# A change to a kernel

A Trainium2 kernel in Tile. Each change is traced through the code before it is run; then its result is given, and at the end why.

## The inputs

From the reference program:

~~~python
D_MODEL = 1024
BATCH = 1
SEQ = 512
DEPTH = 1
CHUNK = 64
N_MIXERS = 3
N_LAYERS_A = len(range(0, DEPTH, N_MIXERS))
N_LAYERS_B = len(range(1, DEPTH, N_MIXERS))
N_LAYERS_C = len(range(2, DEPTH, N_MIXERS))
RMS_EPS = 1e-6
D_FF = 4 * D_MODEL
CONV_W = 4
GDN_DK = 128
GDN_DV = 128
GDN_HEADS = D_MODEL // GDN_DK
GDN_QK = GDN_HEADS * GDN_DK
GDN_V = GDN_HEADS * GDN_DV
GDN_CONV_CH = 2 * GDN_QK + GDN_V
GDN_IN = GDN_CONV_CH + GDN_V + 2 * GDN_HEADS
S5_GROUP = 16
S5_GROUPS = D_MODEL // S5_GROUP
S5_STATE = 64
M2_INNER = 2 * D_MODEL
M2_HEAD_DIM = 64
M2_HEADS = M2_INNER // M2_HEAD_DIM
M2_GROUPS = 8
M2_HPG = M2_HEADS // M2_GROUPS
M2_STATE = 128
M2_BC = M2_GROUPS * M2_STATE
M2_CONV_CH = M2_INNER + 2 * M2_BC
M2_IN = M2_INNER + M2_CONV_CH + M2_HEADS
HEAD_DIM = 64
CONV_HEADS = 4
ATTN_HEADS = 8
SGU_HEADS = 4
CONV_W_2 = CONV_HEADS * HEAD_DIM
ATTN_W = ATTN_HEADS * HEAD_DIM
SGU_W = SGU_HEADS * HEAD_DIM
D_MIX = CONV_W_2 + ATTN_W + SGU_W
CONV_WIDTH = 3
def setup_inputs(seed=0):
    out = dict(first_inputs(seed))
    for name, value in second_inputs(seed + 1).items():
        if name != "x":
            out[name + "_2"] = value
    return out
def setup_inputs(seed=0):
    import zlib
    import numpy as np
    out = dict(_drawn_inputs(seed))
    spreads = {}
    factors = {'norm_mlp_g': 2.73,
     'gdn_o_norm_g': 3.709,
     'q_norm_g_2': 5.472,
     'k_norm_g_2': 7.43,
     'sgu_norm_g_2': 6.456,
     'sgu_b_2': 4.743,
     'norm3_g_2': 35.703}
    for name, (base, spread) in spreads.items():
        noise = np.random.default_rng([zlib.crc32(name.encode()), seed]).standard_normal(out[name].shape)
        drawn = base * np.exp(spread * noise) if base else spread * noise
        out[name] = __import__('jax').numpy.asarray(drawn.astype(out[name].dtype))
    for name, factor in factors.items():
        out[name] = (out[name] * factor).astype(out[name].dtype)
    return out
~~~

## The kernel

This version passes the check below. Parts that the changes do not touch are left out, as marked.

~~~python
from contextlib import ExitStack
import concourse.bass as bass
import concourse.tile as tile
from concourse import mybir
from concourse._compat import with_exitstack
F32 = mybir.dt.float32
R = mybir.dt.float32r
BF16 = mybir.dt.bfloat16
AF = mybir.ActivationFunctionType
ALU = mybir.AluOpType
MUL, ADD, SUB, MAX, MIN = ALU.mult, ALU.add, ALU.subtract, ALU.max, ALU.min
P = 128
T = 512
KD = 8
NH = 8
NC = 4
STEP = 655
MM = 213
TR = 107
US = 6
UM = 5
UK = 3
WR = 2
PACE = 2800
OD = 4500
RD = 2000
HD = 4500
GD = 5500
R0 = 2500
R1 = 7500
RO = 4000
PL = 5
SQ = 2500
OQ = 8000
LAG = 2
MD = 1800
MS = 4000
WARM = 5
_SP = [
    ("g1", 8), ("conv", 96), ("go", 1), ("gm", 8), ("gf", 8), ("ga", 8), ("conv2", 6),
    ("qg", 1), ("kg", 1), ("g2", 8), ("g3", 8), ("alog", 8), ("dtb", 8),
]
# ... lines 43 to 46 left out
NSP = _n
class Mix:
    def __init__(self):
        self.now = 0
        self.sides = []
        self.filler = None
    def add(self, gen, delay=0):
        self.sides.append([self.now + delay, len(self.sides), gen])
    def _step(self, s):
        try:
            cost, delay = next(s[2])
        except StopIteration:
            self.sides.remove(s)
            return
        self.now += cost
        s[0] = self.now + delay
    def tick(self, cost):
        self.now += cost
        while self.sides:
            s = min(self.sides, key=lambda s: s[0])
            if s[0] > self.now:
                return
            self._step(s)
    def wait(self):
        s = min(self.sides, key=lambda s: s[0])
        if s[0] > self.now + 200 and self.filler is not None:
            cost = next(self.filler, None)
            if cost is not None:
                self.now += cost
                return
            self.filler = None
        self.now = max(self.now, s[0])
        self._step(s)
    def drain(self):
        while self.sides:
            self.wait()
class Big:
    def __init__(self, pool, name, dt):
        self.pool, self.name, self.dt, self.t = pool, name, dt, [None, None]
    def half(self, i):
        if self.t[i] is None:
            self.t[i] = self.pool.tile([P, 4, T], self.dt, tag="b", name=self.name)
        return self.t[i]
    def __getitem__(self, k):
        return self.half(k // 4)[:, k % 4]
    def chunks(self, k):
        return self[k].rearrange("p (c i) -> p c i", c=NC)
    def group(self, hg, c):
        return self.half(hg)[:, :, c * P:(c + 1) * P]
@with_exitstack
def tile_gdn_then_mix(ctx: ExitStack, tc: tile.TileContext, A: dict, out: bass.AP):
# ... lines 98 to 100 left out
    cst = ctx.enter_context(tc.tile_pool(name="cst", bufs=1))
    wp = ctx.enter_context(tc.tile_pool(name="wp", bufs=2))
    bp = ctx.enter_context(tc.tile_pool(name="bp", bufs=17))
    kp = ctx.enter_context(tc.tile_pool(name="kp", bufs=3))
    up = ctx.enter_context(tc.tile_pool(name="up", bufs=4))
    sp = ctx.enter_context(tc.tile_pool(name="sp", bufs=2))
    psm = ctx.enter_context(tc.tile_pool(name="psm", bufs=2, space=bass.MemoryType.PSUM))
    psg = ctx.enter_context(tc.tile_pool(name="psg", bufs=6, space=bass.MemoryType.PSUM))
    dr = ctx.enter_context(tc.tile_pool(name="dr", bufs=1, space=bass.MemoryType.DRAM))
    mix = Mix()
    def big(name, dt=F32):
        return Big(bp, name, dt)
    def k4(name, dt=F32, shape=(P, 2 * T)):
        return kp.tile(list(shape), dt, tag="k4", name=name)
    def um(name, shape=(P, T)):
        return up.tile(list(shape), F32, tag="um", name=name, bufs=UM)
    def us(name, shape=(P, T)):
        return up.tile(list(shape), F32, tag="us", name=name, bufs=US)
    def uk(name, shape=(P, T)):
        return up.tile(list(shape), F32, tag="uk", name=name, bufs=UK)
    def st(name, shape):
        return sp.tile(list(shape), F32, tag=name, name=name)
    def pmm(shape=(P, T), name="mm"):
        return psm.tile(list(shape), F32, tag="mm", name=name)
    def pg(shape=(P, 4, P), name="pg"):
        return psg.tile(list(shape), F32, tag="g", name=name)
    def f(ap):
        return ap.bitcast(F32)
    def split(src, H, L, scale=1.0, eng=v, pin=False):
        i = s.activation(out=H, in_=src, func=AF.Copy, scale=scale)
        if pin:
            tc.keep_in_program_order(i)
        if isinstance(scale, float):
            eng.tensor_tensor(out=L, in0=src, in1=f(H), op=SUB)
        else:
            v.scalar_tensor_tensor(out=L, in0=src, scalar=scale, in1=f(H), op0=MUL, op1=SUB)
    stores = []
    def wunit(ap, eng=v):
        n = ap.shape[1]
        raw = wp.tile([P, 1024], F32, tag="wr", name="wr", bufs=WR)
        nc.sync.dma_start(out=raw[:, :n], in_=ap)
        while stores:
            nc.sync.dma_start(**stores.pop(0))
        H = wp.tile([P, 1024], R, tag="wh", name="wh")
        L = wp.tile([P, 1024], R, tag="wl", name="wl")
        s.copy(H[:, :n], raw[:, :n])
        eng.tensor_tensor(out=L[:, :n], in0=raw[:, :n], in1=f(H[:, :n]), op=SUB)
        return H, L
    def stream(aps):
        w = wunit(aps[0])
        for ap in aps[1:] + [None]:
            nxt = wunit(ap) if ap is not None else None
            yield w
            w = nxt
    def mm3(ps, wH, wL, xH, xL, first, last):
        pe.matmul(ps, lhsT=wH, rhs=xH, start=first, stop=False)
        pe.matmul(ps, lhsT=wH, rhs=xL, start=False, stop=False)
        pe.matmul(ps, lhsT=wL, rhs=xH, start=False, stop=last)
    def proj(w_ap, xH, xL, order=range(KD), eng=v, ps=None):
        H, L = w_ap if isinstance(w_ap, tuple) else wunit(w_ap, eng)
        ps = pmm() if ps is None else ps
        for i, k in enumerate(order):
            o = slice(k * P, (k + 1) * P)
            mm3(ps, H[:, o], L[:, o], xH[k], xL[k], i == 0, i == KD - 1)
            if i < KD - 1:
                mix.tick(STEP)
        mix.now += STEP
        return ps
    def rsqrt(alloc, m, shape, pin=False):
        y0 = alloc("rs_y", shape)
        ln = s.activation(out=y0, in_=m, func=AF.Ln)
        if pin:
            tc.keep_in_program_order(ln)
        s.activation(out=y0, in_=y0, func=AF.Exp, scale=-0.5)
        t = alloc("rs_t", shape)
        v.tensor_tensor(out=t, in0=y0, in1=y0, op=MUL)
        v.scalar_tensor_tensor(out=t, in0=t, scalar=-0.5, in1=m, op0=MUL, op1=MUL)
        v.scalar_tensor_tensor(out=t, in0=t, scalar=1.5, in1=y0, op0=ADD, op1=MUL)
        return t
    def table(name):
        tc.keep_in_program_order(nc.scalar.preload_act_table_set(name))
    def sq_acc(acc, src, first, scale=1.0, eng=g, pin=False):
        t = acc if first else um("sq")
        i = s.activation(out=t, in_=src, func=AF.Square, scale=scale)
        if pin:
            tc.keep_in_program_order(i)
        if not first:
            eng.tensor_tensor(out=acc, in0=acc, in1=t, op=ADD)
    def row_sums(acc):
        ps = pg((P, NC), "prow")
        for c in range(NC):
            pe.matmul(ps[:, c:c + 1], lhsT=acc[:, c * P:(c + 1) * P], rhs=ones[:, 0:1], start=True, stop=True)
        return ps
    def mean_eps(acc):
        m = st("mn", (P, NC))
        v.tensor_scalar(out=m, in0=row_sums(acc), scalar1=1.0 / 1024, scalar2=1e-6, op0=MUL, op1=ADD)
        return m
    def spread(col):
        ps = pg((P, T), "pspread")
        for c in range(NC):
            pe.matmul(ps[:, c * P:(c + 1) * P], lhsT=col[:, c:c + 1].to_broadcast([P, P]), rhs=ident, start=True, stop=True)
        return ps
    def row_form(ps, lhs, rhs):
        for c in range(NC):
            pe.matmul(ps[32 * c:32 * c + 32], lhsT=lhs(c), rhs=rhs(c), start=True, stop=True)
        return ps
    def mean_rows(acc):
        m = us("m", (P, P))
        ps = row_form(pg((P, P), "prow"), lambda c: ones, lambda c: acc[:, c * P:(c + 1) * P])
        v.tensor_scalar(out=m, in0=ps, scalar1=1.0 / 1024, scalar2=1e-6, op0=MUL, op1=ADD)
        return m
    def over_rows(dst, t, name):
        d = dr.tile([NC, P], F32, name=name)
        nc.sync.dma_start(out=d, in_=t[0:P:32])
        over(dst.rearrange("p (c i) -> p c i", c=NC), d)
    def store(ps, n, name):
        t = sp.tile([n, P], F32, tag="row", name="row", bufs=1)
        s.copy(t, ps)
        d = dr.tile([n, P], F32, name=name)
        nc.sync.dma_start(out=d, in_=t)
        return d
    def over(dst, d):
        n = dst.shape[0]
        nc.sync.dma_start(out=dst, in_=d.unsqueeze(0).to_broadcast([n] + list(d.shape)))
    ones = cst.tile([P, 32], F32, name="ones")
    ident = cst.tile([P, P], F32, name="ident")
    tri = cst.tile([P, P], F32, name="tri")
    prm = cst.tile([P, NSP], F32, name="prm")
    v.memset(ones, 1.0)
    table("natural_log_exp_and_others")
    def par(name, j=0, n=1):
        o, _ = _OFF[name]
        return prm[:, o + j:o + j + n]
    def raw_half(raw, ap, i):
        nc.sync.dma_start(out=raw[:, 512 * i:512 * i + 512], in_=ap[:, 512 * i:512 * i + 512])
    x = big("x")
    cs = A["cst"]
    w0 = [[wp.tile([P, 1024], dt, tag=tag, name=tag, bufs=n) for dt, tag, n in ((F32, "wr", WR), (R, "wh", 2), (R, "wl", 2))] for _ in range(2)]
    wab = us("wab", (P, KD, 32))
    def load_x(k):
        nc.sync.dma_start(out=x[k], in_=A["xT"][:, k])
    def load_w(w, i):
        o = slice(512 * i, 512 * i + 512)
        nc.sync.dma_start(out=w0[w][0][:, o], in_=A["wqkv"][(8, 0)[w]][:, o])
# ... lines 245 to 259 left out
    xH, xL = big("xH", R), big("xL", R)
    pab, pk0, pq0, pss = pg((P, T), "pab0"), pg((P, T), "mm"), pg((P, T), "mm"), pg((P, T), "pss0")
    sq = [(um if k < 4 else us)("sq") for k in range(KD)]
    def first(k, w):
        o = slice(k * P, (k + 1) * P)
        mm3((pk0, pq0)[w], w0[w][1][:, o], w0[w][2][:, o], xH[k], xL[k], k == 0, k == KD - 1)
    def first_ab(half):
        for j in range(4):
            k = 4 * half + j
            pe.matmul(pab[32 * j:32 * j + 32], lhsT=wab[:, k], rhs=x[k], start=half == 0, stop=half == 1)
    def first_sq(half):
        for j in range(4):
            pe.matmul(pss[32 * j:32 * j + 32], lhsT=ones, rhs=sq[4 * half + j], start=half == 0, stop=half == 1)
    def square(k):
        if k in (1, 3, 5):
            i = v.tensor_tensor(out=sq[k], in0=x[k], in1=x[k], op=MUL)
        else:
            i = s.activation(out=sq[k], in_=x[k], func=AF.Square)
        tc.keep_in_program_order(i)
    def split_w(w, i):
        o = slice(512 * i, 512 * i + 512)
        r_, H, L = w0[w]
        split(r_[:, o], H[:, o], L[:, o], pin=True)
# ... lines 283 to 305 left out
    sel = cst.tile([P, 32], F32, name="sel")
    v.tensor_reduce(out=sel, in_=ident.rearrange("p (j m) -> p m j", j=4), op=ADD, axis=mybir.AxisListType.X)
    first(4, 1)
    units = stream([A["wqkv"][i] for h in range(1, NH) for i in (8 + h, h)] + [A["wgate"][h] for h in range(NH)] + [A["wqkv"][16 + h] for h in range(NH)])
# ... lines 310 to 314 left out
    r1 = cst.tile([P, NC], F32, name="r1")
# ... lines 316 to 324 left out
    cw = cst.tile([P, 16, 4], F32, name="cw")
    g.tensor_scalar(out=cw.rearrange("p a b -> p (a b)"), in0=par("conv", 0, 64), scalar1=0.5, scalar2=None, op0=MUL)
    gt = cst.tile([P, NC, NH], F32, name="gt")
    beta = cst.tile([P, NC, NH], F32, name="beta")
    ngt = cst.tile([P, NC, NH], F32, name="ngt")
    ea = cst.tile([P, NH], F32, name="ea")
    s.activation(out=ea, in_=par("alog", 0, NH), func=AF.Exp)
    gate_rows = []
    def gates():
# ... lines 334 to 344 left out
        v.tensor_scalar(out=a0, in0=a0, scalar1=-1.0, scalar2=None, op0=MUL)
        v.tensor_tensor(out=gt, in0=a0, in1=ea.unsqueeze(1).to_broadcast([P, NC, NH]), op=MUL)
        v.tensor_scalar(out=beta, in0=beta, scalar1=1.0, scalar2=None, op0=ADD)
        v.reciprocal(out=beta, in_=beta)
        yield 100, GD
        pn = pg((P, NC, NH), "pn")
        pc = pg((NC * NH, P), "pc")
        pe.matmul(pc, lhsT=gt.rearrange("p c h -> p (c h)"), rhs=tri, start=True, stop=True)
        gate_rows.append(store(pc, NC * NH, "cum_d").rearrange("(c h) i -> h c i", h=NH))
        pe.matmul(pn, lhsT=tri, rhs=gt.rearrange("p c h -> p (c h)"), start=True, stop=True)
        v.tensor_scalar(out=ngt, in0=pn, scalar1=-1.0, scalar2=None, op0=MUL)
    kg, qg, kd, QK, N = big("kg"), big("qg"), big("kd"), big("QK"), big("N")
    Nd = bp.tile([P, 32, 32], F32, tag="b", name="Nd")
    ssk = cst.tile([P, NH, NC], F32, name="ssk")
    ssq = cst.tile([P, NH, NC], F32, name="ssq")
    sj = cst.tile([P, NH, NC], F32, name="sj")
    cd = cst.tile([P, NH, NC], F32, name="cd")
    def conv(ps, w):
        t = um("t")
        v.tensor_tensor(out=t, in0=ps, in1=r1B, op=MUL)
        u = um("u")
        s.activation(out=u, in_=t, func=AF.Copy, scale=w(3))
        for d in (1, 2, 3):
            v.scalar_tensor_tensor(out=u[:, d:], in0=t[:, :T - d], scalar=w(3 - d), in1=u[:, d:], op0=MUL, op1=ADD)
        return t, u
    def conv_silu(ps, m, dst):
        th, u = conv(ps, lambda d: cw[:, m, d:d + 1])
        s.activation(out=th, in_=u, func=AF.Tanh)
        v.scalar_tensor_tensor(out=dst, in0=th.rearrange("p (c i) -> p c i", c=NC), scalar=1.0,
                               in1=u.rearrange("p (c i) -> p c i", c=NC), op0=ADD, op1=MUL)
    def head(h, kq):
# ... lines 376 to 378 left out
        E = us("E", (P, NC, P))
        g.affine_select(out=E, in_=eg, pattern=[[0, NC], [1, P]], compare_op=ALU.is_ge, fill=-1e30, base=0, channel_multiplier=-1)
        s.activation(out=eg, in_=eg, func=AF.Exp)
        for c in range(NC):
            s.activation(out=E[:, c], in_=E[:, c], func=AF.Exp, bias=ngt[:, c, h:h + 1])
        g.tensor_copy(cd[:, h], eg[:, :, P - 1])
        yield 0, 200
        pk = pg(name="pk")
        for c in range(NC):
            pe.transpose(pk[:, c], kq[:, c, 0], ident)
        for c in range(NC):
            s.activation(out=st("jk", (P, P)), in_=pk[:, c], func=AF.Square, accum_out=ssk[:, h, c:c + 1])
        for c in range(NC):
            s.activation(out=kd.chunks(h)[:, c], in_=pk[:, c], func=AF.Copy, scale=E[:, c, P - 1:P])
        rk = st("rk", (P, NC))
        v.tensor_scalar(out=rk, in0=ssk[:, h], scalar1=1e-6, scalar2=None, op0=ADD)
        v.reciprocal(out=rk, in_=rk)
        v.tensor_tensor(out=sj[:, h], in0=rk, in1=beta[:, :, h], op=MUL)
        v.tensor_tensor(out=kg.chunks(h), in0=kq[:, :, 0], in1=eg, op=MUL)
        yield 4 * TR, 2600
        pq = pg(name="pq")
        for c in range(NC):
            pe.transpose(pq[:, c], kq[:, c, 1], ident)
        for c in range(NC):
            s.activation(out=st("jk", (P, P)), in_=pq[:, c], func=AF.Square, accum_out=ssq[:, h, c:c + 1])
        v.tensor_tensor(out=qg.chunks(h), in0=kq[:, :, 1], in1=eg, op=MUL)
        yield 4 * TR, 300
        for half in range(2):
            pM = pg((P, 2, 2, P), "pM")
            for cc in range(2):
                c = 2 * half + cc
                pe.matmul(pM[:, cc], lhsT=kq[:, c, 0], rhs=kq[:, c], start=True, stop=True)
            for cc in range(2):
                c = 2 * half + cc
                v.scalar_tensor_tensor(out=N.chunks(h)[:, c], in0=pM[:, cc, 0], scalar=sj[:, h, c:c + 1], in1=E[:, c], op0=MUL, op1=MUL)
            v.tensor_tensor(out=QK.chunks(h)[:, 2 * half:2 * half + 2], in0=pM[:, :, 1], in1=E[:, 2 * half:2 * half + 2], op=MUL)
            if not half:
                yield 4 * MM, 300
        for b in range(4):
            q = slice(32 * b, 32 * b + 32)
            (s.copy if h == 7 else g.tensor_copy)(Nd[q, 4 * h:4 * h + 4], N.chunks(h)[q, :, q])
        yield 4 * MM, 0
    ahead = [next(units)]
    def unit():
        ps = proj(ahead[0], xH, xL)
        ahead[0] = next(units, None)
        return ps
    kq = k4("kq", shape=(P, NC, 2, P))
# ... lines 427 to 430 left out
    mix.add(head(0, kq), 6500)
    for h in range(1, NH):
        kq = k4("kq", shape=(P, NC, 2, P))
        conv_silu(unit(), 8 + h, kq[:, :, 0])
# ... lines 435 to 439 left out
    G_d = dr.tile([NH, P, T], F32, name="G_d")
    def gate(h):
        ps = unit()
        z = um("z")
        G = um("G")
        if h < 2:
            v.scalar_tensor_tensor(out=z, in0=ps, scalar=0.5, in1=r1B, op0=MUL, op1=MUL)
            s.activation(out=G, in_=z, func=AF.Tanh)
            v.scalar_tensor_tensor(out=G, in0=G, scalar=1.0, in1=z, op0=ADD, op1=MUL)
        else:
            v.tensor_tensor(out=z, in0=ps, in1=r1B, op=MUL)
            s.activation(out=G, in_=z, func=AF.Silu)
        stores.append(dict(out=G_d[h], in_=G))
        mix.tick(0)
    gate(0)
    gate(1)
    mix.drain()
    sk = cst.tile([P, NH, NC], F32, name="sk")
    ske = st("a0", (P, NH, NC))
    v.tensor_scalar(out=ske, in0=ssk, scalar1=1e-6, scalar2=None, op0=ADD)
    table("natural_log_exp_and_others")
    rsk = rsqrt(st, ske, (P, NH, NC), True)
    v.tensor_tensor(out=sk, in0=ske, in1=rsk, op=MUL)
    table("silu_and_others")
    Z = k4("Z", shape=(P, 32, 32))
    Xd = k4("Xd", shape=(P, 32, 32))
    X = big("X")
# ... lines 467 to 479 left out
    V = big("V")
    made = [0, 0]
    def v_side(h, vT):
        pv = pg(name="pv")
        for c in range(NC):
            pe.transpose(pv[:, c], vT[:, c], ident)
        v.tensor_tensor(out=V.chunks(h), in0=pv, in1=sk[:, h].unsqueeze(2).to_broadcast([P, NC, P]), op=MUL)
        made[h // 4] += 1
        yield 4 * TR, 0
    def merge(hg):
        Xg = X.half(hg).rearrange("p h (c i) -> p (h c) i", c=NC)
        Ng = N.half(hg).rearrange("p h (c i) -> p (h c) i", c=NC)
        def quarter(a, b):
            return slice(32 * (2 * a + b), 32 * (2 * a + b) + 32)
# ... lines 494 to 497 left out
        Q = us("Q", (P, 16, 32))
# ... lines 499 to 534 left out
    pp_d = dr.tile([KD, P, T], F32, name="pp_d")
    def ple_load():
        pHL = bp.tile([P, 4, T], R, tag="b", name="pHL")
        for k in range(2):
            praw = us("praw")
            nc.sync.dma_start(out=praw, in_=A["pT"][:, k])
            split(praw, pHL[:, k], pHL[:, 2 + k])
        return pHL
    def ple(pHL):
        for m in range(KD):
            if m % 4 == 0:
                H, L = wunit(A["wple"][m // 4])
# ... lines 547 to 557 left out
    XD, XT = k4("XD", shape=(P, 32, 32)), k4("XT", shape=(P, 32, 32))
    def inverse_blocks():
        v.transpose(out=XT.rearrange("p t j -> p j t"), in_=Xd)
        v.transpose(out=XD.rearrange("p t i -> p i t"), in_=Xd.rearrange("p j i -> p i j"))
        for i in range(2):
            Xh = X.half(i).rearrange("p h (c i) -> p (h c) i", c=NC)
            for b in range(4):
                q = slice(32 * b, 32 * b + 32)
                put = g.tensor_copy if i else (s.copy, v.tensor_copy)[b % 2]
                j = put(Xh[q, :, q], XD[q, 16 * i:16 * i + 16])
                if i + b == 0:
                    tc.keep_in_program_order(j)
# ... lines 570 to 586 left out
    S = k4("S", shape=(P, NH, P))
    yH, yL = big("yH", R), big("yL", R)
    sso = cst.tile([P, NH, NC], F32, name="sso")
    sqe = cst.tile([P, NH, NC], F32, name="sqe")
# ... lines 591 to 611 left out
    def rec(hg):
# ... lines 613 to 616 left out
        for c in range(NC):
# ... lines 618 to 637 left out
            for j, h in h4:
                if c:
                    pe.matmul(po[:, j], lhsT=qg.chunks(h)[:, c], rhs=S[:, h], start=True, stop=False)
                pe.matmul(po[:, j], lhsT=QK.chunks(h)[:, c], rhs=y[:, j], start=not c, stop=True)
            if c < NC - 1:
                if c:
                    for j, h in h4:
                        v.scalar_tensor_tensor(out=S[:, h], in0=S[:, h], scalar=cd[:, h, c:c + 1], in1=pS[:, j], op0=MUL, op1=ADD)
                else:
                    s.copy(S[:, hs], pS)
            po_done.append(c)
            mix.add(rec_out(c, hg, po), 100)
            yield (12 if 0 < c < 3 else 8) * MM, 600 if c else 1200
    mix.add(rec(0), R0)
    mix.add(rec(1), R1)
    while len(po_done) < 2 * NC:
        mix.wait()
    h = big("h")
    for k in range(0, KD, 2):
        nc.sync.dma_start(out=h.half(k // 4)[:, k % 4:k % 4 + 2], in_=A["xT"][:, k:k + 2])
    xH, xL = big("x1H", R), big("x1L", R)
    acc = uk("acc")
    for cost in mix.filler or ():
        mix.now += cost
    mix.filler = None
    head2 = [(wunit(A["wo"][m]), pmm()) for m in range(2)]
    def out_half(m, i):
        (H, L), ps = head2[m]
        t = slice(256 * i, 256 * i + 256)
        for k in range(KD):
            o = slice(k * P, (k + 1) * P)
            mm3(ps[:, t], H[:, o], L[:, o], yH[k][:, t], yL[k][:, t], k == 0, k == KD - 1)
            mix.tick(STEP // 2)
    out_half(0, 0)
    out_half(1, 0)
    mix.drain()
    for m in range(KD):
        if m < 2:
            out_half(m, 1)
            ps = head2[m][1]
        else:
            ps = proj(A["wo"][m], yH, yL)
        v.tensor_tensor(out=h[m], in0=h[m], in1=ps, op=ADD)
        split(h[m], xH[m], xL[m], par("gm", m))
        sq_acc(acc, h[m], m == 0)
    rr_n = []
    def mlp(acc, xH, xL, w1, w2, final):
        def norm():
            m_ = mean_rows(acc)
            v.reciprocal(out=m_, in_=m_)
            over_rows(rr, m_, f"rr_d{len(rr_n)}")
            rr_n.append(0)
            yield 300, 0
        rr = uk("rr")
        mix.add(norm(), 8000)
        for half in range(2):
            fH = [big("fH", R) for _ in range(2)]
            fL = [big("fL", R) for _ in range(2)]
            for j in range(16):
                ps = proj(w1[16 * half + j], xH, xL)
                mix.tick(0)
                t = um("t")
                s.activation(out=t, in_=ps, func=AF.Relu)
                t2 = um("t2")
                v.tensor_tensor(out=t2, in0=t, in1=t, op=MUL)
                split(t2, fH[j // 8][j % 8], fL[j // 8][j % 8])
            for m in range(KD):
                ps = pmm()
                for q in range(2):
                    H, L = wunit(w2[4 * m + 2 * half + q])
                    for k in range(KD):
                        o = k * P
                        mm3(ps, H[:, o:o + P], L[:, o:o + P], fH[q][k], fL[q][k], q + k == 0, q + k == KD)
                mix.tick(16 * STEP)
                t = um("t3")
                v.tensor_tensor(out=t, in0=ps, in1=rr, op=MUL)
                (v if half else g).tensor_tensor(out=h[m], in0=h[m], in1=t, op=ADD)
                if half:
                    final(m)
    gfga = cst.tile([P, KD], F32, name="gfga")
    g.tensor_tensor(out=gfga, in0=par("gf", 0, KD), in1=par("ga", 0, KD), op=MUL)
    aA, aB = uk("aA"), uk("aB")
    uH, uL = big("uH", R), big("uL", R)
    def final1(m):
        e = v if m > 5 else g
        sq_acc(aA, h[m], m == 0, eng=e)
        sq_acc(aB, h[m], m == 0, scale=par("gf", m), eng=e)
        split(h[m], uH[m], uL[m], gfga[:, m:m + 1])
    mlp(acc, xH, xL, A["w1"], A["w2"], final1)
    rcB = uk("rcB")
    rfB = us("rfB")
    rct = cst.tile([P, NC], F32, name="rct")
    def norms():
        m1 = mean_rows(aA)
        ps = row_form(pg((P, P), "prow"), lambda c: ones, lambda c: aB[:, c * P:(c + 1) * P])
        W = us("W", (P, 4, P))
        rfr, m2, rcr = W[:, 0], W[:, 1], W[:, 2]
        v.tensor_copy(rfr, rsqrt(us, m1, (P, P)))
        v.tensor_tensor(out=m2, in0=ps, in1=rfr, op=MUL)
        v.scalar_tensor_tensor(out=m2, in0=m2, scalar=1.0 / 1024, in1=rfr, op0=MUL, op1=MUL)
        v.tensor_scalar(out=m2, in0=m2, scalar1=1e-6, scalar2=None, op0=ADD)
        v.tensor_tensor(out=rcr, in0=rfr, in1=rsqrt(us, m2, (P, P)), op=MUL)
        v.scalar_tensor_tensor(out=epsR, in0=m1, scalar=1e-6, in1=m2, op0=MUL, op1=MUL)
        over_rows(rcB, rcr, "rc_d")
        over_rows(rfB, rfr, "rf_d")
        yield
        ps = pg((P, P), "prc")
        pe.transpose(ps, rcr, ident)
        v.tensor_copy(rct, ps[:, 0:P:32])
        yield
    def scale_h():
        for m in range(KD):
            v.scalar_tensor_tensor(out=h[m], in0=h[m], scalar=par("gf", m), in1=rfB, op0=MUL, op1=MUL)
            yield 0, 3000
    sga, sgb = (bp.tile([P, 2048], F32, tag="b", name="sgc") for _ in range(2))
# ... lines 753 to 758 left out
    eye16, msk16 = cst.tile([P, P], BF16, name="eye16"), cst.tile([P, P], BF16, name="msk16")
    g.tensor_copy(eye16, ident)
    g.tensor_scalar(out=msk16, in0=tri, scalar1=-1e30, scalar2=None, op0=MUL)
    qg8 = cst.tile([P, 1], F32, name="qg8")
    g.tensor_scalar(out=qg8, in0=par("qg"), scalar1=0.125, scalar2=None, op0=MUL)
    g.tensor_tensor(out=wsT, in0=wsT, in1=tri.unsqueeze(1).to_broadcast([P, 4, P]), op=MUL)
    yH, yL = big("y2H", R), big("y2L", R)
    Vt = bp.tile([P, NC, T], F32, tag="b", name="Vt")
    cv = k4("cv", shape=(P, NC, 256))
    cu = k4("cu", shape=(P, 2, T))
    done = set()
    def token_major(units, n, kper, fin, hook=lambda u, i: None):
        pv = [pmm((P, n), "ptm") if n == T and c < 2 else pg((P, n), "ptm") for c in range(NC)]
        for u, ap in enumerate(units):
            H, L = wunit(ap)
            last = n == T and u == len(units) - 1
            for i in range(kper * NC):
                kk, c = (i % kper, i // kper) if last else (i // NC, (i + 2) % NC)
                k = u * kper + kk
                cs_ = slice(c * P, (c + 1) * P)
                o = slice(kk * n, kk * n + n)
                pe.matmul(pv[c], lhsT=uH[k][:, cs_], rhs=H[:, o], start=k == 0, stop=False)
                pe.matmul(pv[c], lhsT=uL[k][:, cs_], rhs=H[:, o], start=False, stop=False)
                pe.matmul(pv[c], lhsT=uH[k][:, cs_], rhs=L[:, o], start=False, stop=k == KD - 1)
                mix.tick(STEP * n // T)
                if k == KD - 1:
                    fin(c, pv[c])
                hook(u, i)
    def cv_done(c, ps):
        s.activation(out=cv[:, c], in_=ps, func=AF.Gelu, scale=rct[:, c:c + 1])
    def v_done(c, ps):
        if c % 2:
            s.activation(out=Vt[:, c], in_=ps, func=AF.Copy, scale=rct[:, c:c + 1])
        else:
            v.tensor_scalar(out=Vt[:, c], in0=ps, scalar1=rct[:, c:c + 1], scalar2=None, op0=MUL)
    def sgu():
# ... lines 795 to 798 left out
        v.tensor_scalar(out=vm, in0=vm, scalar1=1.0 / 64, scalar2=1e-6, op0=MUL, op1=ADD)
        vr = rsqrt(st, vm, (P, 16), True)
        g.tensor_tensor(out=vn.rearrange("p (a e) -> p a e", e=64), in0=cvf.rearrange("p (a e) -> p a e", e=64),
                        in1=vr.unsqueeze(2).to_broadcast([P, 16, 64]), op=MUL)
# ... lines 803 to 805 left out
        for pr in range(2):
            psv = pg(name="psv")
            for c in range(NC):
                for j in range(2):
                    hd = 2 * pr + j
                    pe.matmul(psv[64 * j:64 * j + 64, c], lhsT=vn4[:, c, 64 * hd:64 * hd + 64], rhs=wsT[:, hd], start=True, stop=True)
            t = us("t", (P, NC, P))
            v.tensor_tensor(out=t, in0=psv, in1=bB[:, pr].unsqueeze(1).to_broadcast([P, NC, P]), op=ADD)
            tf = t.rearrange("p c i -> p (c i)")
            g.tensor_tensor(out=tf, in0=tf, in1=cu[:, pr], op=MUL)
            split(tf, yH[6 + pr], yL[6 + pr])
            yield 8 * 112, 0
    def qk_norm(hp, qk, pcs):
        yield 0, SQ
        pss = pg((P, 2, P), "pss")
        for w in range(2):
            row_form(pss[:, w], lambda c: bd[:, 48:80], lambda c: qk[:, w, c * P:(c + 1) * P])
        mq = us("mq", (P, 2, P))
        v.scalar_tensor_tensor(out=mq, in0=pss, scalar=1.0 / 64, in1=epsR.unsqueeze(1).to_broadcast([P, 2, P]), op0=MUL, op1=ADD)
        rq = rsqrt(us, mq, (P, 2, P))
        d = dr.tile([NC, 2, 2, P], F32, name=f"rq_d{hp}")
        nc.sync.dma_start(out=d.rearrange("c e w i -> (c e) w i"), in_=rq[0:P:16])
        for e in range(2):
            for w in range(2):
                over(qk[64 * e:64 * e + 64, w].rearrange("p (c i) -> p c i", c=NC), d[:, e, w])
        yield 600, OQ
        for w in range(2):
            v.scalar_tensor_tensor(out=qk[:, w], in0=pcs[w], scalar=(qg8, par("kg"))[w], in1=qk[:, w], op0=MUL, op1=MUL)
        ready[hp] = (qk[:, 0], qk[:, 1])
        yield 0, 0
    banks = ((3,), (0, 2), (1,))
    ready, wTs = {}, {}
    def scores(hp, b2):
        q, k = ready[hp]
        if b2 == 0:
            wTs[hp] = [bp.tile([P, NC, T], F32, tag="b", name="wT") for _ in range(2)]
        pzs = [pg((P, T), "pz") for _ in range(2)]
        n = 0
        for qb in banks[b2]:
            w = (qb + 1) * P
            for e in range(2):
                rows = slice(64 * e, 64 * e + 64)
                pe.matmul(pzs[e][:, n:n + w], lhsT=q[rows, qb * P:qb * P + P], rhs=k[rows, 0:w], start=True, stop=False)
            for e in range(2):
                pe.matmul(pzs[e][:, n + w - P:n + w], lhsT=eye16, rhs=msk16, start=False, stop=True)
            n += w
        fly = []
        for e in range(2):
            pz = pzs[e][:, 0:n]
            a = us("a")[:, 0:n]
            s.activation(out=a, in_=pz, func=AF.Abs)
            s.activation(out=a, in_=a, func=AF.Exp, scale=-1.0)
            s.activation(out=a, in_=a, func=AF.Ln, bias=1.0)
            v.scalar_tensor_tensor(out=a, in0=pz, scalar=0.0, in1=a, op0=MAX, op1=ADD)
            v.tensor_tensor_scan(out=a[:, ::-1], data0=rst[b2 == 1][:, 0:n], data1=a[:, ::-1], initial=0.0, op0=MUL, op1=ADD)
            v.tensor_tensor(out=a, in0=pz, in1=a, op=SUB)
            s.activation(out=a, in_=a, func=AF.Exp)
            fly.append((hp, b2, e, a, n))
        return fly
    def weights(hp, b2, e, a, n):
        pt = pg(name="pwt")
        for j in range(n // P):
            pe.transpose(pt[:, j], a[:, j * P:(j + 1) * P], ident)
        j = 0
        for qb in banks[b2]:
            (s.copy if e else v.tensor_copy)(wTs[hp][e][:, 0:qb + 1, qb * P:(qb + 1) * P], pt[:, j:j + qb + 1])
            j += qb + 1
    def attn_out(hp):
        while "V" not in done:
            yield 0, 1000
        po = pg((P, T), "po2")
        for kb in range(NC):
            for e in range(2):
                hd = 2 * hp + e
                pe.matmul(po[64 * e:64 * e + 64, kb * P:], lhsT=Vt[:, kb, 64 * hd:64 * hd + 64],
                          rhs=wTs[hp][e][:, kb, kb * P:], start=kb == 0, stop=kb == NC - 1)
            if kb == 0:
                yield 8 * TR, 0
        s.copy(yH[2 + hp], po)
        v.tensor_tensor(out=yL[2 + hp], in0=po, in1=f(yH[2 + hp]), op=SUB)
        yield 8 * TR, 0
    def attend():
        seq = [(hp, b2, e) for hp in range(4) for b2 in range(3) for e in range(2)]
        fly = []
        for i in range(len(seq) + LAG):
            cost = 0
            if i < len(seq) and seq[i][2] == 0:
                hp, b2 = seq[i][:2]
                if b2 == 0:
                    while hp not in ready:
                        yield 0, 500
                    yield 0, RD
                fly += scores(*seq[i][:2])
                cost += fly[-1][-1] * 5 // 3
            if i >= LAG:
                w = fly.pop(0)
                weights(*w)
                cost += w[-1] * 5 // 6
                if w[1:3] == (2, 1):
                    mix.add(attn_out(w[0]), OD)
            yield cost, max(PACE - cost, 300)
    def conv_part(m):
        ps = proj(A["win2"][2 + 3 * m], uH, uL)
        mix.tick(0)
        t = um("tc")
        v.tensor_tensor(out=t, in0=ps, in1=rcB, op=MUL)
        g.tensor_tensor(out=t, in0=t, in1=rcB, op=MUL)
        ps = proj(A["win2"][3 + 3 * m], uH, uL)
        mix.tick(0)
        v.tensor_tensor(out=t, in0=ps, in1=t, op=MUL)
        y = um("yc")
        s.activation(out=y, in_=t, func=AF.Copy, scale=par("conv2", 3 * m + 2))
        for d in (1, 2):
            v.scalar_tensor_tensor(out=y[:, d:], in0=t[:, :T - d], scalar=par("conv2", 3 * m + 2 - d), in1=y[:, d:], op0=MUL, op1=ADD)
        g.tensor_tensor(out=y, in0=y, in1=rcB, op=MUL)
        ps = proj(A["win2"][4 + 3 * m], uH, uL)
        mix.tick(0)
        v.tensor_tensor(out=y, in0=ps, in1=y, op=MUL)
        split(y, yH[m], yL[m])
    def qk_pair(hp):
        qk = k4("qk", shape=(P, 2, T))
        pcs = []
        for w in range(2):
            ps = proj(A["win2"][8 + 2 * hp + w], uH, uL)
            pc = um("pc")
            s.copy(pc, ps)
            s.activation(out=qk[:, w], in_=ps, func=AF.Square)
            pcs.append(pc)
            mix.tick(0)
        mix.add(qk_norm(hp, qk, pcs), 0)
    nrm = norms()
    token_major([A["wcv"][i] for i in range(2)], 256, 4, cv_done, lambda u, i: next(nrm) if (u, i) in ((0, 10), (1, 11)) else None)
    for m in range(2):
        ps = proj(A["win2"][m], uH, uL)
        mix.tick(0)
        t = um("t")
        v.tensor_tensor(out=t, in0=ps, in1=rcB, op=MUL)
        s.activation(out=cu[:, m], in_=t, func=AF.Gelu)
    table("natural_log_exp_and_others")
    sg = sgu()
    mix.add(sg, next(sg)[1])
    mix.add(scale_h(), 0)
    mix.add(attend())
    qk_pair(0)
    qk_pair(1)
    token_major([A["wv"][i] for i in range(4)], 512, 2, v_done)
    done.add("V")
    qk_pair(2)
    qk_pair(3)
    conv_part(0)
    conv_part(1)
    mix.drain()
    xH, xL = big("x2H", R), big("x2L", R)
    acc = uk("acc")
    for m in range(KD):
        ps = proj(A["wo2"][m], yH, yL, (0, 1, 6, 7, 2, 3, 4, 5))
        v.tensor_tensor(out=h[m], in0=h[m], in1=ps, op=ADD)
        split(h[m], xH[m], xL[m], par("g2", m))
        sq_acc(acc, h[m], m == 0)
    a3 = uk("a3")
    uH, uL = big("vH", R), big("vL", R)
    def final2(m):
        sq_acc(a3, h[m], m == 0, eng=v if m > 5 else g)
        split(h[m], uH[m], uL[m], par("g3", m))
    mlp(acc, xH, xL, A["w3"], A["w4"], final2)
    r3 = uk("r3")
    def norm3():
        over_rows(r3, rsqrt(us, mean_rows(a3), (P, P)), "r3_d")
        yield 300, 0
    mix.add(norm3(), 3000)
    for m in range(KD):
# ... lines 977 to 979 left out
        def embed(cols, ps):
            v.tensor_tensor(out=t[:, cols], in0=ps, in1=r3[:, cols], op=MUL)
            s.activation(out=t[:, cols], in_=t[:, cols], func=AF.Sigmoid)
            v.tensor_tensor(out=t[:, cols], in0=t[:, cols], in1=pp[:, cols], op=MUL)
            v.tensor_tensor(out=t[:, cols], in0=t[:, cols], in1=h[m][:, cols], op=ADD)
            nc.sync.dma_start(out=out[:, m, cols], in_=t[:, cols])
        if m < KD - 1:
            ps = proj(A["wg"][m], uH, uL, ps=pg((P, T), "mm") if m < 2 else None)
            mix.tick(0)
            embed(slice(0, T), ps)
            continue
        H, L = wunit(A["wg"][m])
        for c in (slice(0, 256), slice(256, 512)):
            ps = pmm((P, 256), "mmh")
            for k in range(KD):
                o = slice(k * P, (k + 1) * P)
                mm3(ps, H[:, o], L[:, o], uH[k][:, c], uL[k][:, c], k == 0, k == KD - 1)
            embed(c, ps)
def prep(inputs):
    import numpy as np
    def a(n):
        return np.asarray(inputs[n])
    def fm(x):
        d = x.shape[1]
        return np.ascontiguousarray(x.T.reshape(d // P, P, -1).transpose(1, 0, 2))
    def wt(w, kg=KD):
        K, M = w.shape
        nk, nm = K // P, M // P
        t = w.reshape(nk // kg, kg, P, nm, P).transpose(3, 0, 2, 1, 4)
        return np.ascontiguousarray(t.reshape(nm * (nk // kg), P, kg * P))
    def col(x):
        return x.reshape(-1, P).T
    w_in = a("gdn_w_in")[0]
    wple = a("w_ple_proj_2")[0]
    A = {
# ... lines 1015 to 1019 left out
        "wab": np.ascontiguousarray(np.pad(w_in[:, 4096:].reshape(KD, P, 16).transpose(1, 0, 2), ((0, 0), (0, 0), (0, 16)))),
        "wo": wt(a("gdn_w_out")[0]),
        "w1": wt(a("mlp_w1")[0]),
        "w2": wt(a("mlp_w2")[0]),
        "wo2": wt(a("w_out_2")[0]),
        "w3": wt(a("w_ff1_2")[0]),
        "w4": wt(a("w_ff2_2")[0]),
        "wg": wt(a("w_ple_gate_2")[0]),
    }
    w2 = a("w_in_2")[0]
    ab, ac, ah, q, k, v, cu, cv = np.split(w2, list(np.cumsum([256, 256, 256, 512, 512, 512, 256])), axis=1)
    t = [cu]
    for m in range(2):
# ... lines 1033 to 1038 left out
    gv = np.tile(a("sgu_norm_g_2")[0], (P, 1))
# ... lines 1040 to 1046 left out
    prm = {
# ... lines 1048 to 1054 left out
        "qg": np.tile(a("q_norm_g_2")[0], 2)[:, None],
        "kg": np.tile(a("k_norm_g_2")[0], 2)[:, None],
        "g2": col(a("norm2_g_2")[0]),
        "g3": col(a("norm3_g_2")[0]),
        "alog": np.tile(a("gdn_a_log")[0], (P, 1)),
        "dtb": np.tile(a("gdn_dt_bias")[0], (P, 1)),
# ... lines 1061 to 1068 left out
def kernel(**inputs):
# ... lines 1070 to 1072 left out
    A = prep(inputs)
    nc = bacc.Bacc("TRN2", target_bir_lowering=False, num_devices=1)
    aps = {n: nc.dram_tensor(f"in_{n}", a.shape, mybir.dt.from_np(a.dtype), kind="ExternalInput").ap() for n, a in A.items()}
    out = nc.dram_tensor("out_0", (P, KD, T), F32, kind="ExternalOutput").ap()
# ... lines 1077 to 1082 left out
~~~

## The check

Each version is built for the chip and then run in the instruction-level simulator with its race detector on. The run must end, and the outputs must be finite and agree with the reference within bounds. A version can fail by a data race, a semaphore race, a deadlock, NaN or inf, wrong values, a read of memory that it has not written, or a refusal by the build. The simulator fills memory that was never written with NaN and refuses most reads of bytes that still belong to an earlier tile. Tile gives a tile its slot at its first write; tiles of one tag take their slots in the order in which the code first writes them, while other ready work may be reordered; a deadlock over slots is found when the kernel is built.

## Change 1, to the kernel above

~~~diff
--- before.py
+++ after.py
@@ -33,7 +33,8 @@
 SQ = 2500
 OQ = 8000
 LAG = 2
-MD = 1800
+GAP = 1800
+MD = 3500
 MS = 4000
 WARM = 5
 _SP = [
@@ -156,8 +157,18 @@
         pe.matmul(ps, lhsT=wH, rhs=xH, start=first, stop=False)
         pe.matmul(ps, lhsT=wH, rhs=xL, start=False, stop=False)
         pe.matmul(ps, lhsT=wL, rhs=xH, start=False, stop=last)
-    def proj(w_ap, xH, xL, order=range(KD), eng=v, ps=None):
-        H, L = w_ap if isinstance(w_ap, tuple) else wunit(w_ap, eng)
+    plan, asked = [], []
+    def ask():
+        while plan and len(asked) < 2:
+            key = plan.pop(0)
+            asked.append((key, wunit(A[key[0]][key[1]])))
+    def take(*key):
+        ask()
+        k, w = asked.pop(0)
+        assert k == key, (k, key)
+        return w
+    def proj(w_ap, xH, xL, order=range(KD), ps=None):
+        H, L = w_ap
         ps = pmm() if ps is None else ps
         for i, k in enumerate(order):
             o = slice(k * P, (k + 1) * P)
@@ -165,6 +176,7 @@
             if i < KD - 1:
                 mix.tick(STEP)
         mix.now += STEP
+        ask()
         return ps
     def rsqrt(alloc, m, shape, pin=False):
         y0 = alloc("rs_y", shape)
@@ -382,6 +394,8 @@
         for c in range(NC):
             s.activation(out=E[:, c], in_=E[:, c], func=AF.Exp, bias=ngt[:, c, h:h + 1])
         g.tensor_copy(cd[:, h], eg[:, :, P - 1])
+        while n_made:
+            diagonal(n_made.pop(), g.tensor_copy)
         yield 0, 200
         pk = pg(name="pk")
         for c in range(NC):
@@ -395,7 +409,7 @@
         v.reciprocal(out=rk, in_=rk)
         v.tensor_tensor(out=sj[:, h], in0=rk, in1=beta[:, :, h], op=MUL)
         v.tensor_tensor(out=kg.chunks(h), in0=kq[:, :, 0], in1=eg, op=MUL)
-        yield 4 * TR, 2600
+        yield 4 * TR, 3600
         pq = pg(name="pq")
         for c in range(NC):
             pe.transpose(pq[:, c], kq[:, c, 1], ident)
@@ -414,10 +428,15 @@
             v.tensor_tensor(out=QK.chunks(h)[:, 2 * half:2 * half + 2], in0=pM[:, :, 1], in1=E[:, 2 * half:2 * half + 2], op=MUL)
             if not half:
                 yield 4 * MM, 300
+        n_made.append(h)
+        while h == NH - 1 and n_made:
+            diagonal(n_made.pop(), s.copy)
+        yield 4 * MM, 0
+    n_made = []
+    def diagonal(h, put):
         for b in range(4):
             q = slice(32 * b, 32 * b + 32)
-            (s.copy if h == 7 else g.tensor_copy)(Nd[q, 4 * h:4 * h + 4], N.chunks(h)[q, :, q])
-        yield 4 * MM, 0
+            put(Nd[q, 4 * h:4 * h + 4], N.chunks(h)[q, :, q])
     ahead = [next(units)]
     def unit():
         ps = proj(ahead[0], xH, xL)
@@ -676,10 +695,20 @@
             out_half(m, 1)
             ps = head2[m][1]
         else:
-            ps = proj(A["wo"][m], yH, yL)
+            ps = proj(wunit(A["wo"][m]), yH, yL)
         v.tensor_tensor(out=h[m], in0=h[m], in1=ps, op=ADD)
         split(h[m], xH[m], xL[m], par("gm", m))
         sq_acc(acc, h[m], m == 0)
+    def mlp_plan(w1, w2):
+        for half in range(2):
+            plan.extend((w1, 16 * half + j) for j in range(16))
+            plan.extend((w2, 4 * m + 2 * half + q) for m in range(KD) for q in range(2))
+    mlp_plan("w1", "w2")
+    plan += [("wcv", 0), ("wcv", 1), ("win2", 0), ("win2", 1)] + [("win2", 8 + i) for i in range(4)]
+    plan += [("wv", i) for i in range(4)] + [("win2", 12 + i) for i in range(4)] + [("win2", 2 + i) for i in range(6)]
+    plan += [("wo2", m) for m in range(KD)]
+    mlp_plan("w3", "w4")
+    plan += [("wg", m) for m in range(KD)]
     rr_n = []
     def mlp(acc, xH, xL, w1, w2, final):
         def norm():
@@ -694,7 +723,7 @@
             fH = [big("fH", R) for _ in range(2)]
             fL = [big("fL", R) for _ in range(2)]
             for j in range(16):
-                ps = proj(w1[16 * half + j], xH, xL)
+                ps = proj(take(w1, 16 * half + j), xH, xL)
                 mix.tick(0)
                 t = um("t")
                 s.activation(out=t, in_=ps, func=AF.Relu)
@@ -704,10 +733,11 @@
             for m in range(KD):
                 ps = pmm()
                 for q in range(2):
-                    H, L = wunit(w2[4 * m + 2 * half + q])
+                    H, L = take(w2, 4 * m + 2 * half + q)
                     for k in range(KD):
                         o = k * P
                         mm3(ps, H[:, o:o + P], L[:, o:o + P], fH[q][k], fL[q][k], q + k == 0, q + k == KD)
+                    ask()
                 mix.tick(16 * STEP)
                 t = um("t3")
                 v.tensor_tensor(out=t, in0=ps, in1=rr, op=MUL)
@@ -723,7 +753,7 @@
         sq_acc(aA, h[m], m == 0, eng=e)
         sq_acc(aB, h[m], m == 0, scale=par("gf", m), eng=e)
         split(h[m], uH[m], uL[m], gfga[:, m:m + 1])
-    mlp(acc, xH, xL, A["w1"], A["w2"], final1)
+    mlp(acc, xH, xL, "w1", "w2", final1)
     rcB = uk("rcB")
     rfB = us("rfB")
     rct = cst.tile([P, NC], F32, name="rct")
@@ -769,8 +799,8 @@
     done = set()
     def token_major(units, n, kper, fin, hook=lambda u, i: None):
         pv = [pmm((P, n), "ptm") if n == T and c < 2 else pg((P, n), "ptm") for c in range(NC)]
-        for u, ap in enumerate(units):
-            H, L = wunit(ap)
+        for u, key in enumerate(units):
+            H, L = take(*key)
             last = n == T and u == len(units) - 1
             for i in range(kper * NC):
                 kk, c = (i % kper, i // kper) if last else (i // NC, (i + 2) % NC)
@@ -781,6 +811,8 @@
                 pe.matmul(pv[c], lhsT=uL[k][:, cs_], rhs=H[:, o], start=False, stop=False)
                 pe.matmul(pv[c], lhsT=uH[k][:, cs_], rhs=L[:, o], start=False, stop=k == KD - 1)
                 mix.tick(STEP * n // T)
+                if i == kper * NC - 1:
+                    ask()
                 if k == KD - 1:
                     fin(c, pv[c])
                 hook(u, i)
@@ -840,15 +872,18 @@
         if b2 == 0:
             wTs[hp] = [bp.tile([P, NC, T], F32, tag="b", name="wT") for _ in range(2)]
         pzs = [pg((P, T), "pz") for _ in range(2)]
+        ends = []
         n = 0
         for qb in banks[b2]:
             w = (qb + 1) * P
             for e in range(2):
                 rows = slice(64 * e, 64 * e + 64)
-                pe.matmul(pzs[e][:, n:n + w], lhsT=q[rows, qb * P:qb * P + P], rhs=k[rows, 0:w], start=True, stop=False)
+                pe.matmul(pzs[e][:, n:n + w], lhsT=q[rows, qb * P:qb * P + P], rhs=k[rows, 0:w], start=n == 0, stop=False)
+            n += w
+            ends.append(n)
+        for n_ in ends:
             for e in range(2):
-                pe.matmul(pzs[e][:, n + w - P:n + w], lhsT=eye16, rhs=msk16, start=False, stop=True)
-            n += w
+                pe.matmul(pzs[e][:, n_ - P:n_], lhsT=eye16, rhs=msk16, start=False, stop=n_ == n)
         fly = []
         for e in range(2):
             pz = pzs[e][:, 0:n]
@@ -896,21 +931,21 @@
                         yield 0, 500
                     yield 0, RD
                 fly += scores(*seq[i][:2])
-                cost += fly[-1][-1] * 5 // 3
+                yield fly[-1][-1] * 5 // 3, GAP
             if i >= LAG:
                 w = fly.pop(0)
                 weights(*w)
                 cost += w[-1] * 5 // 6
                 if w[1:3] == (2, 1):
                     mix.add(attn_out(w[0]), OD)
-            yield cost, max(PACE - cost, 300)
+            yield cost, max((PACE if seq[min(i, len(seq) - 1)][2] else PACE - GAP) - cost, 300)
     def conv_part(m):
-        ps = proj(A["win2"][2 + 3 * m], uH, uL)
+        ps = proj(take("win2", 2 + 3 * m), uH, uL)
         mix.tick(0)
         t = um("tc")
         v.tensor_tensor(out=t, in0=ps, in1=rcB, op=MUL)
         g.tensor_tensor(out=t, in0=t, in1=rcB, op=MUL)
-        ps = proj(A["win2"][3 + 3 * m], uH, uL)
+        ps = proj(take("win2", 3 + 3 * m), uH, uL)
         mix.tick(0)
         v.tensor_tensor(out=t, in0=ps, in1=t, op=MUL)
         y = um("yc")
@@ -918,7 +953,7 @@
         for d in (1, 2):
             v.scalar_tensor_tensor(out=y[:, d:], in0=t[:, :T - d], scalar=par("conv2", 3 * m + 2 - d), in1=y[:, d:], op0=MUL, op1=ADD)
         g.tensor_tensor(out=y, in0=y, in1=rcB, op=MUL)
-        ps = proj(A["win2"][4 + 3 * m], uH, uL)
+        ps = proj(take("win2", 4 + 3 * m), uH, uL)
         mix.tick(0)
         v.tensor_tensor(out=y, in0=ps, in1=y, op=MUL)
         split(y, yH[m], yL[m])
@@ -926,7 +961,7 @@
         qk = k4("qk", shape=(P, 2, T))
         pcs = []
         for w in range(2):
-            ps = proj(A["win2"][8 + 2 * hp + w], uH, uL)
+            ps = proj(take("win2", 8 + 2 * hp + w), uH, uL)
             pc = um("pc")
             s.copy(pc, ps)
             s.activation(out=qk[:, w], in_=ps, func=AF.Square)
@@ -934,9 +969,9 @@
             mix.tick(0)
         mix.add(qk_norm(hp, qk, pcs), 0)
     nrm = norms()
-    token_major([A["wcv"][i] for i in range(2)], 256, 4, cv_done, lambda u, i: next(nrm) if (u, i) in ((0, 10), (1, 11)) else None)
+    token_major([("wcv", i) for i in range(2)], 256, 4, cv_done, lambda u, i: next(nrm) if (u, i) in ((0, 10), (1, 11)) else None)
     for m in range(2):
-        ps = proj(A["win2"][m], uH, uL)
+        ps = proj(take("win2", m), uH, uL)
         mix.tick(0)
         t = um("t")
         v.tensor_tensor(out=t, in0=ps, in1=rcB, op=MUL)
@@ -948,7 +983,7 @@
     mix.add(attend())
     qk_pair(0)
     qk_pair(1)
-    token_major([A["wv"][i] for i in range(4)], 512, 2, v_done)
+    token_major([("wv", i) for i in range(4)], 512, 2, v_done)
     done.add("V")
     qk_pair(2)
     qk_pair(3)
@@ -958,7 +993,7 @@
     xH, xL = big("x2H", R), big("x2L", R)
     acc = uk("acc")
     for m in range(KD):
-        ps = proj(A["wo2"][m], yH, yL, (0, 1, 6, 7, 2, 3, 4, 5))
+        ps = proj(take("wo2", m), yH, yL, (0, 1, 6, 7, 2, 3, 4, 5))
         v.tensor_tensor(out=h[m], in0=h[m], in1=ps, op=ADD)
         split(h[m], xH[m], xL[m], par("g2", m))
         sq_acc(acc, h[m], m == 0)
@@ -967,7 +1002,7 @@
     def final2(m):
         sq_acc(a3, h[m], m == 0, eng=v if m > 5 else g)
         split(h[m], uH[m], uL[m], par("g3", m))
-    mlp(acc, xH, xL, A["w3"], A["w4"], final2)
+    mlp(acc, xH, xL, "w3", "w4", final2)
     r3 = uk("r3")
     def norm3():
         over_rows(r3, rsqrt(us, mean_rows(a3), (P, P)), "r3_d")
@@ -984,11 +1019,11 @@
             v.tensor_tensor(out=t[:, cols], in0=t[:, cols], in1=h[m][:, cols], op=ADD)
             nc.sync.dma_start(out=out[:, m, cols], in_=t[:, cols])
         if m < KD - 1:
-            ps = proj(A["wg"][m], uH, uL, ps=pg((P, T), "mm") if m < 2 else None)
+            ps = proj(take("wg", m), uH, uL, ps=pg((P, T), "mm") if m < 2 else None)
             mix.tick(0)
             embed(slice(0, T), ps)
             continue
-        H, L = wunit(A["wg"][m])
+        H, L = take("wg", m)
         for c in (slice(0, 256), slice(256, 512)):
             ps = pmm((P, 256), "mmh")
             for k in range(KD):
~~~

### Trace

1. Diff in order.
 - Constants: `GAP = 1800` is new; `MD` goes 1800 to 3500, and its use is not printed.
 - `plan`, `asked`, `ask`, `take`: weights are prefetched through tags `wr`, `wh`, `wl` (2 slots each). `proj` takes a pair only and calls `ask()` last.
 - `head`: the copy into `Nd` moves to `diagonal`, one head later. One delay goes 2600 to 3600.
 - `wo` calls `wunit` explicitly; `plan` is filled after it.
 - `mlp`, `token_major`, `conv_part`, `qk_pair`, `wo2`, `wg` use `take`.
 - `scores`: `start` and `stop` flags and the mask matmul order change in the `pz` banks.
 - `attend`: a new yield comes between `scores` and `weights`, affecting tags `us` and `g`.

2. Does the plan agree with the takes? `assert k == key` would stop the build otherwise.
 - mlp half 0 takes w1 0..15, then `4 * m + 2 * half + q`: 0,1,4,5,...,28,29. Half 1 takes w1 16..31, then 2,3,6,7,...,30,31. `mlp_plan` gives the same.
 - Next come wcv 0,1 and win2 0,1. `qk_pair(0)` and `qk_pair(1)` take 8..11; then wv 0..3; pairs 2 and 3 take 12..15.
 - `conv_part(0)` takes 2,3,4 and `conv_part(1)` takes 5,6,7. Then wo2 0..7, w3/w4, wg 0..7.
 - The plan lists exactly this, and the keys are tuples on both sides. No printed side generator calls `take`. The orders agree.

3. Do the two `wh` slots suffice?
 - First take: `ask` makes units 0 and 1, then unit 0 is popped and `asked` is [1]. Its eight `mm3` calls are emitted, then `ask()` makes unit 2 in unit 0's slot. All readers of unit 0 are already emitted.
 - Middle trip, unit u: `asked` is [u+1] while u is in use, and unit u+2 is made only after u's matmuls. In the w2 loop `ask()` stands after the k loop of each q. In `token_major` it stands at `i == kper * NC - 1`, after the last three matmuls.
 - Last: `plan` is empty at the final take, which pops unit 7, and the two column halves read H and L with nothing queued behind.
 - During wo and the earlier `unit()` calls `plan` is empty, so the new `ask()` in `proj` does nothing. `head2` holds two units then, undisturbed.

4. Can the earlier fill deadlock ACT, DVE or SP? `s.copy` into unit u+2's H waits for unit u's matmuls. The eviction of u's PSUM tile follows it and waits for the same matmuls. Those matmuls need H and L of u, made earlier. The raw load waits for the H and L conversion of unit u. Every such wait points at earlier code, so this forms no cycle.

5. Are all callers of `proj` converted? Printed calls pass `ahead[0]` (a pair from `stream`), `wunit(...)` or `take(...)`. None passes `eng`. Lines 427 to 439 are partly left out and are not judged.

6. Does each head's `Nd` block get written?
 - Head 0 appends 0 after its N writes. Head 1's first section pops it with `g.tensor_copy`. Head 7's first section pops 6; at its end head 7 appends 7 and copies it by `s.copy`.
 - Could head 6 finish after head 7? Heads are two projections apart, about 10480 units, while one head's delays and costs sum near 7000 by the printed yields. Even with overlap a leftover is popped at head 7's end if the earlier head ended first.
 - `diagonal` and `n_made` are defined before the first `mix.add(head(0, kq), 6500)` steps anything.
 - Operands are SBUF to SBUF with matching partitions q. `gate` calls and `mix.drain()` precede the later phase.

7. Does the later first write of `Nd` break tag `b`? The 17 slots hold x 2, xH/xL 4, five Bigs 10 and Nd 1, which is 17. Nd is now first written in head 1, still before head 4's second halves. The order within the tag is kept.

8. `scores`, bank (0, 2).
 - qb 0: columns 0:128 with `start=n == 0` true. It clears the bank's bits, overwrites, and sets those columns.
 - qb 2: n=128, w=384, start false. Columns 128:512 have clear bits, so they are overwritten, then set. This is the idiom the Trainium skill's page "PSUM — Partial Sum Buffer" names: first_mm only on the first matmul in the bank, with disjoint columns.
 - Masks: ends [128, 512], so columns 0:128 and 384:512 accumulate onto set bits. Bank (3,): mask 384:512. Bank (1,): n=256, mask 128:256. These are the diagonal blocks.
 - Is the missing `stop` on the first mask harmful? The same page says last_mm has no observable effect on hardware. Before, columns 128:384 also had no stop of their own.
 - Could qb 2 run before qb 0's clear? Both write the same bank of the same tile on PE, so Tile keeps their queue order, and that page states matmuls complete in program order. Each `pzs[e]` is its own bank, so the row tiles do not share one.

9. The new yield in `attend`, tag `us` with 6 slots.
 - i=0: scores give 2 `a` tiles. i=2: scores give 4, then the yield, then one pop gives 3. i=3 leaves 2. Last: i=22 scores, then pops at 23, 24, 25 empty `fly`. At the new yield 4 are held, where 3 was the old maximum.
 - `qk_norm` may step there: mq, rs_y, rs_t make 4 + 3 = 7. Does rs_t wait for ever? It needs an oldest `a` released, whose readers are the transposes of `weights`, emitted later.
 - Those transposes need `a`, already complete, and a `g` bank. pss is the earlier `g` tile, released by mq's own instruction; pz tiles are released within `scores`. Nothing in them depends on rs_t, and `rsqrt(us, mq, ...)` has pin False. They are ready work that can be placed ahead, so the slot frees.
 - rfB also uses `us` until `scale_h` ends, eight steps 3000 apart, near 24000. The first scores come near 24000 (10480 + 2500 + 600 + 8000 + 2000). The overlap is brief and resolves the same way.

10. Popping after the yield: `fly` is local and only `attend` touches it. `wTs[hp]` is created in `scores` before its `weights`. `seq[min(i, 23)][2]` is 1 in the two tail trips, so no index overruns. At about 3650 + 2800 per pair the pace slows; `qk_pair(3)` needs the k4 slot of qk 0, whose last scores come near 43000, before its write.

11. Weighing. `MD` and the left-out callers cannot be traced. The riskiest new access is the start=False matmul into `pzs[e][:, n:n + w]`, closed by `start=n == 0` on the same bank. The seven-against-six count in `us` is the remaining doubt, over a slot deadlock at build. The forecast is a pass.

Verdict before the run: it passes the check (chance of passing: 80 in 100).

### Result

The version passed the check. It also gave the right result on a Trainium2 chip.

## Why change 1 passed

A near version read memory that it had not written, or went out of bounds:

~~~text
RuntimeError: Attempt to read data for sbuf tensor N_489 (id: 88) accessed memory that's uninitialized
~~~

From that version to this one:

~~~diff
--- before.py
+++ after.py
@@ -395,6 +395,6 @@
             s.activation(out=E[:, c], in_=E[:, c], func=AF.Exp, bias=ngt[:, c, h:h + 1])
         g.tensor_copy(cd[:, h], eg[:, :, P - 1])
-        if h:
-            diagonal(h - 1, g.tensor_copy)
+        while n_made:
+            diagonal(n_made.pop(), g.tensor_copy)
         yield 0, 200
         pk = pg(name="pk")
@@ -429,7 +429,9 @@
             if not half:
                 yield 4 * MM, 300
-        if h == NH - 1:
-            diagonal(h, s.copy)
+        n_made.append(h)
+        while h == NH - 1 and n_made:
+            diagonal(n_made.pop(), s.copy)
         yield 4 * MM, 0
+    n_made = []
     def diagonal(h, put):
         for b in range(4):
@@ -877,10 +879,10 @@
             for e in range(2):
                 rows = slice(64 * e, 64 * e + 64)
-                pe.matmul(pzs[e][:, n:n + w], lhsT=q[rows, qb * P:qb * P + P], rhs=k[rows, 0:w], start=True, stop=False)
+                pe.matmul(pzs[e][:, n:n + w], lhsT=q[rows, qb * P:qb * P + P], rhs=k[rows, 0:w], start=n == 0, stop=False)
             n += w
             ends.append(n)
         for n_ in ends:
             for e in range(2):
-                pe.matmul(pzs[e][:, n_ - P:n_], lhsT=eye16, rhs=msk16, start=False, stop=True)
+                pe.matmul(pzs[e][:, n_ - P:n_], lhsT=eye16, rhs=msk16, start=False, stop=n_ == n)
         fly = []
         for e in range(2):
~~~

It holds because the copy into `Nd` is tied to the event that makes it legal. The change moves the diagonal copy of a head's `N` into the first section of a later head. That is safe only if the earlier head has already emitted its `scalar_tensor_tensor(out=N.chunks(h)...)` writes, and `Mix` interleaves the generators by time, so a head's number alone does not prove it.

Here `n_made.append(h)` stands after both halves have written `N`. The loop `while n_made: diagonal(n_made.pop(), g.tensor_copy)` therefore copies finished heads only, and head 7 empties the list at its own end.

The near version called `diagonal(h - 1, g.tensor_copy)` under `if h:`. Its message, a read of uninitialized sbuf tensor `N_489`, fits a head reaching its first section before its predecessor had written all of `N`. Which head did so is not named. Head 1 is likely: with the printed 6500 and the printed yields alone, head 0's second half is due near 12608, while two projections take 10480. Head 1's own delay is left out.

The deciding rule comes from the code and the message: a read emitted before its write is not repaired by Tile.

The trace in hindsight. The forecast was right. Step 6 decided it, but weakly.
Step 6: "about 10480 units, while one head's delays and costs sum near 7000". The printed yields sum to 6960, but head 0 also starts 6500 late, and the near run shows a head's `N` being read before it was written. The append after the writes was noted, but not named as the guard. "Head 1's first section pops it" and step 7's "first written in head 1" are not shown: by the likely timing above the list is still empty there, and head 2 pops 0. That is still before head 4, so the order in tag `b` holds.
Step 9: scale_h "near 24000"; eight steps have seven gaps, so the last read of `rfB` is at 21000. "pops at 23, 24, 25 empty `fly`" is true but leaves out that i=22 pops too, four pops for four tiles.
Step 10: "near 43000"; from the trace's own start, 23580 + 2 × 6453 = 36486.
The result settles the `us` doubt of step 9 and the left-out use of `MD`; step 5 left some callers unjudged.

To carry over. When a read is moved from one interleaved generator into a later one, check that it is gated by a record made after the last write is emitted, not by an index or by estimated delays.
